# A change to a kernel

A Trainium2 kernel in Tile. Each change is traced through the code before it is run; then its result is given, and at the end why.

## The inputs

From the reference program:

~~~python
D_MODEL = 1024
BATCH = 1
SEQ = 512
DEPTH = 2
DEC_BATCH = 1
DEC_SEQ = 512
PAST_LEN = 128
N_MIXERS = 2
EXPAND = 2
D_INNER = EXPAND * D_MODEL
N_HEADS = 8
DA_HEAD_DIM = D_INNER // (2 * N_HEADS)
DA_V_DIM = 2 * DA_HEAD_DIM
DA_QK_WIDTH = 2 * N_HEADS * DA_HEAD_DIM
DA_IN = 2 * DA_QK_WIDTH + 2 * D_INNER
ROPE_THETA = 10000.0
Q_BLOCK = 128
RET_QK_DIM = D_MODEL // N_HEADS
RET_V_DIM = D_INNER // N_HEADS
RET_QK_WIDTH = N_HEADS * RET_QK_DIM
RET_IN = 2 * RET_QK_WIDTH + 2 * D_INNER
RET_CHUNK = 128
RET_ROT_BASE = 10000.0
N_ATTN_LAYERS = (DEPTH + 1) // 2
N_RET_LAYERS = DEPTH // 2
NORM_EPS = 1e-6
SUBLN_EPS = 1e-5
kernel_name = "diffattn_retnet_bidir_encoder"
_drawn_inputs = setup_inputs
def setup_inputs(seed: int = 0) -> dict:
    key = jax.random.key(seed)
    ks = jax.random.split(key, 16)
    f32 = jnp.float32
    base_decay = jnp.log(-jnp.log1p(-(2.0 ** (-5.0 - jnp.arange(N_HEADS, dtype=f32)))))
    return {
        "x_prompt": jax.random.normal(ks[0], (BATCH, SEQ, D_MODEL), f32),
        "x_sample": jax.random.normal(ks[1], (DEC_BATCH, DEC_SEQ, D_MODEL), f32),
        "norm_g": 1.0 + 0.02 * jax.random.normal(ks[2], (DEPTH, D_MODEL), f32),
        "da_w_in": jax.random.normal(ks[3], (N_ATTN_LAYERS, D_MODEL, DA_IN), f32) * D_MODEL ** -0.5,
        "da_lambda_q1": 0.1 * jax.random.normal(ks[4], (N_ATTN_LAYERS, DA_HEAD_DIM), f32),
        "da_lambda_k1": 0.1 * jax.random.normal(ks[5], (N_ATTN_LAYERS, DA_HEAD_DIM), f32),
        "da_lambda_q2": 0.1 * jax.random.normal(ks[6], (N_ATTN_LAYERS, DA_HEAD_DIM), f32),
        "da_lambda_k2": 0.1 * jax.random.normal(ks[7], (N_ATTN_LAYERS, DA_HEAD_DIM), f32),
        "da_subln_g": 1.0 + 0.02 * jax.random.normal(ks[8], (N_ATTN_LAYERS, DA_V_DIM), f32),
        "da_w_out": jax.random.normal(ks[9], (N_ATTN_LAYERS, D_INNER, D_MODEL), f32) * D_INNER ** -0.5,
        "ret_w_in": jax.random.normal(ks[10], (N_RET_LAYERS, D_MODEL, RET_IN), f32) * D_MODEL ** -0.5,
        "ret_decay_fwd": base_decay[None] + 0.1 * jax.random.normal(ks[11], (N_RET_LAYERS, N_HEADS), f32),
        "ret_decay_bwd": base_decay[None] + 0.1 * jax.random.normal(ks[12], (N_RET_LAYERS, N_HEADS), f32),
        "ret_subln_g": 1.0 + 0.02 * jax.random.normal(ks[13], (N_RET_LAYERS, RET_V_DIM), f32),
        "ret_w_out": jax.random.normal(ks[14], (N_RET_LAYERS, D_INNER, D_MODEL), f32) * D_INNER ** -0.5,
        "final_norm_g": 1.0 + 0.02 * jax.random.normal(ks[15], (D_MODEL,), f32),
    }
def setup_inputs(seed=0):
    import zlib
    import numpy as np
    out = dict(_drawn_inputs(seed))
    spreads = {}
    factors = {'da_lambda_q1': 6.61, 'da_subln_g': 5.263, 'ret_subln_g': 5.626, 'final_norm_g': 2.862}
    for name, (base, spread) in spreads.items():
        noise = np.random.default_rng([zlib.crc32(name.encode()), seed]).standard_normal(out[name].shape)
        drawn = base * np.exp(spread * noise) if base else spread * noise
        out[name] = __import__('jax').numpy.asarray(drawn.astype(out[name].dtype))
    for name, factor in factors.items():
        out[name] = (out[name] * factor).astype(out[name].dtype)
    return out
~~~

## The kernel

This version passes the check below. Parts that the changes do not touch are left out, as marked.

~~~python
import itertools
import math
from contextlib import ExitStack
import concourse.bass as bass
import concourse.tile as tile
from concourse import mybir
from concourse._compat import with_exitstack
F32 = mybir.dt.float32
F32R = mybir.dt.float32r
AF = mybir.ActivationFunctionType
ALU = mybir.AluOpType
AX = mybir.AxisListType
P = 128
S = 512
D = 1024
KT = D // P
NT = S // P
NH = 8
NG = 2
DI = 2048
SC = P ** -0.5
EPS = 1e-6
SUB_EPS = 1e-5
LAMBDA_INIT = 0.8 - 0.6 * math.exp(-0.3 * 0)
MAN = [mybir.EngineType.PE, mybir.EngineType.DVE, mybir.EngineType.Activation, mybir.EngineType.Pool,
       mybir.EngineType.SP]
# ... lines 27 to 32 stand in the diff
BANK_OF = dict(P1="x", P6="x", P7="x", P4="x", P5="z", P3="z", P2="y")
OPENS = ("P1", "P5", "P2")
SEQ = ("P1", "P2", "P5", "P6", "P3", "P7", "P4")
class Buf:
    def __init__(self, plan, tag, bufs, make, at=None):
        self.tag, self.make, self.tile = tag, make, None
        self.ring = plan.rings.setdefault(tag, [])
        self.nth = len(self.ring)
        self.ring.append(self)
        self.bufs = bufs
        self.users, self.first = [], None
        self.at = at(self.nth % bufs) if at else None
        self.taken = False
    @property
    def t(self):
        if self.tile is None:
            self.tile = self.make(self.nth % self.bufs)
        return self.tile
    def __getitem__(self, at):
        return self.t[at]
class Plan:
    WINDOW = 24
    AFTER = dict(PE=0.2, DVE=0.12, ACT=0.13, POOL=0.13, SP=0.0)
# ... lines 56 to 63 stand in the diff
        for keys, writes in ((r, False), (w, True)):
            keys = [key if isinstance(key, tuple) else (key, None) for key in keys]
            for thing, part in keys:
                parts = self.state.setdefault(id(thing), {"thing": thing})
                if isinstance(thing, Buf):
                    if thing.nth + thing.bufs < len(thing.ring):
                        late = thing.ring[thing.nth + thing.bufs]
                        assert late.first is None, f"{thing.tag} {thing.nth} is used after its place was taken"
                    if thing.first is None:
                        assert writes, f"{thing.tag} is read before it is written"
                        thing.first = n
                        if thing.nth:
                            before = thing.ring[thing.nth - 1].first
                            assert before is not None, f"{thing.tag}: places are taken out of turn"
                            order.add(before)
                        if thing.nth >= thing.bufs:
                            preds.update(thing.ring[thing.nth - thing.bufs].users)
                        if thing.at:
                            lo, hi = thing.at
                            for b in [b for b in self.places if b.at[0] < hi and lo < b.at[1]]:
                                preds.update(b.users)
                                b.taken = True
                                self.places.remove(b)
                            self.places.append(thing)
                    elif thing.first != n:
                        assert not thing.taken, f"{thing.tag} {thing.nth} is used after its place was taken"
                        order.add(thing.first)
                    thing.users.append(n)
                for q, entry in parts.items():
                    if q == "thing" or not (part is None or q is None or q == part):
                        continue
                    if entry[0] is not None:
                        preds.add(entry[0])
                    if writes:
                        preds.update(entry[1])
                if writes:
                    if part is None:
                        for q in [q for q in parts if q != "thing"]:
                            del parts[q]
                    parts[part] = [n, []]
                else:
                    parts.setdefault(part, [None, []])[1].append(n)
# ... lines 106 to 111 stand in the diff
        ops = self.ops
        n_ops = len(ops)
        succs = [[] for _ in ops]
        for n, (_, _, preds, order, *_) in enumerate(ops):
            for p in preds + order:
                succs[p].append(n)
        late = [0.0] * n_ops
        recent = [0.0] * n_ops
        now = 0.0
        for n, op in enumerate(ops):
            if "PE" in op[0]:
                now = starts[n]
            recent[n] = now
        for n in range(n_ops - 1, -1, -1):
            costs, _, _, _, lands, kb, load = ops[n]
            cost = min(costs.values()) + lands + (1.0 if kb else 0.15)
            at = min((late[s] for s in succs[n]), default=None)
            at = recent[n] + 10.0 if at is None else at - cost
            late[n] = min(at, starts[n]) if "PE" in costs else at
        pe = [n for n in range(n_ops) if "PE" in ops[n][0]]
        place = {n: i for i, n in enumerate(pe)}
        left = [len(op[2]) + len(op[3]) for op in ops]
        ready = [0.0] * n_ops
# ... lines 135 to 142 left out
        def known(n):
            for e in ops[n][0]:
                heapq.heappush(soon[e], (ready[n], n))
# ... lines 146 to 148 left out
        while len(out) < n_ops:
            best = None
            for e in ENGINES:
                while soon[e] and (done[soon[e][0][1]] or soon[e][0][0] <= free[e]):
                    _, n = heapq.heappop(soon[e])
                    if not done[n]:
                        heapq.heappush(avail[e], (place[n] if e == "PE" else late[n], n))
# ... lines 156 to 158 left out
                if avail[e] and not (e == "PE" and avail[e][0][0] > head + self.WINDOW):
                    at = free[e]
                    if e == "SP" and ops[avail[e][0][1]][6] and avail[e][0][0] + drift - self.AHEAD > at:
# ... lines 162 to 164 left out
                elif soon[e]:
                    at = soon[e][0][0]
                if at is not None and (best is None or at < best[0]):
                    best = (at, e)
            assert best is not None, "stuck"
# ... lines 170 to 173 left out
            _, n = heapq.heappop(avail[e])
            costs, _, _, _, lands, kb, load = ops[n]
            done[n] = True
            begin[n] = at
            out.append((n, e))
            cost = costs[e]
            free[e] = at + cost
            end = at + cost + self.AFTER[e]
            if kb:
                bus = max(bus, at + cost) + kb / self.BUS
                end = max(at + cost + lands, bus + 2.0)
            if e == "PE":
                drift = at - starts[n]
                while head < len(pe) and done[pe[head]]:
                    head += 1
            for s in succs[n]:
                same = not kb and e in ops[s][0] and len(ops[s][0]) == 1
# ... lines 191 to 197 stand in the diff
        return out, begin, max(free.values())
    def issue(self, rounds=3):
        starts, now = {}, 0.0
        for n, op in enumerate(self.ops):
            if "PE" in op[0]:
                starts[n] = now
                now += op[0]["PE"]
        best = None
        for _ in range(rounds):
            out, begin, span = self.arrange(starts)
            if best is None or span < best[1]:
                best = (out, span, begin)
            starts = {n: begin[n] for n in starts}
        self.best = best
        for n, e in best[0]:
            costs, fn = self.ops[n][:2]
            if len(costs) > 1:
                fn(e)
            else:
                fn()
# ... lines 218 to 225 left out
):
# ... lines 227 to 229 left out
    plan = Plan()
# ... lines 231 to 234 left out
    pj = ctx.enter_context(tc.tile_pool(name="pj", bufs=1, space=bass.MemoryType.PSUM))
    sc = ctx.enter_context(tc.tile_pool(name="sc", bufs=1, space=bass.MemoryType.PSUM))
    dr = ctx.enter_context(tc.tile_pool(name="dr", bufs=1, space=bass.MemoryType.DRAM))
    SIZE = dict(ws=1024, raw=1024, st=1024, c=512, e=512, m=512, os=1024, on=256, og=256)
    places = {}
    cnt = [0]
    def view(pool, tag, i, size, shape, dt=F32):
        if size % 16 and pool in (cp, wk):
            pool = sm
        if (tag, i) not in places:
            places[tag, i] = pool.tile([P, size], F32, tag=f"{tag}{i}", name=f"{tag}_{i}", bufs=1)
        n = math.prod(shape[1:])
        t = places[tag, i][0:shape[0], 0:n]
# ... lines 248 to 251 left out
        elif len(shape) == 4:
# ... lines 253 to 258 left out
    def work(tag, shape, bufs, dt=F32, name=None):
        size = SIZE.get(tag, shape[1])
        return Buf(plan, tag, bufs, lambda i: view(wk, tag, i, size, shape, dt), lambda i: where(f"{tag}{i}"))
    arena = ar.tile([P, 18 * 1024 + 80], F32R, tag="arena", name="arena")
    def shaped(t, shape):
        if len(shape) == 3:
            return t.rearrange("p (a b) -> p a b", a=shape[1])
        if len(shape) == 4:
            return t.rearrange("p (a b c) -> p a b c", a=shape[1], b=shape[2])
        return t
    def slot(n, shape, dt=F32R, shift=0, tag=None):
        size = math.prod(shape[1:])
        at = None if n in (12, 13) or n >= 20 else n if n < 12 else n - 2
        if at is None:
            assert not shift
            return place(f"b{n}", shape, dt, 1024, cp)
        assert dt == F32R
        lo = 32 + at * 1024 + shift
        return Buf(plan, f"b{n}", 1, lambda i: shaped(arena[:, lo:lo + size], shape), lambda i: (lo, lo + size))
    def place(name, shape, dt=F32, size=1024, pool=None):
        cnt[0] += 1
        label, n = f"b_{cnt[0]}", math.prod(shape[1:])
        def make(i):
            t = (pool or wk).tile([P, size], dt, tag=name, name=label, bufs=1)
            return shaped(t[0:shape[0], 0:n], shape)
        return Buf(plan, name, 1, make, lambda i: where(name))
    def late(kind, i, shape, dt=F32):
# ... lines 286 to 292 stand in the diff
        return late(kind, i % len(LATE[kind]), shape, dt)
    cnt_of = {}
# ... lines 295 to 302 stand in the diff
        return work("ws", shape, WS_BUFS, F32R)
    def raw_t(shape):
        return work("raw", shape, 4)
    def st_t(shape, name="st"):
        return work("st", shape, 3, name=name)
    def c_t(name="c"):
        return work("c", [P, S], 4, name=name)
    def e_t(name="e"):
        return work("e", [P, S], 8, name=name)
    def m_t(name="m"):
        return work("m", [P, S], 4, name=name)
    def os_t(dt=F32R, name="os"):
        return work("os", [P, 2, S], 3, dt, name)
    def col(n=1, tag="col", bufs=4):
        return work(tag, [P, n], bufs)
    BUFS = dict(pj=3, sc=2, o=2, tp=1, x0=1, x1=1, y=1, z=1)
    BANKS = dict(pj=0, sc=3, o=5, tp=7, x0=0, x1=7, y=1, z=2)
    def bank(tag, name=None):
        first = BANKS[tag]
        def make(i):
            n = first + i
            return view(pj if n < 3 else sc, "bank", n, S, [P, S])
        return Buf(plan, tag, BUFS[tag], make, lambda i: where(f"bank{first + i}"))
    def dram(shape, name):
        return dr.tile(shape, F32, tag=name, name=name)
    def run(gen):
        for _ in gen:
            pass
    def step(gen, n=1):
        for _ in range(n):
            next(gen, None)
    def act(n, fn, r, w):
        plan.op("ACT", 0.1 + 0.00083 * n, fn, r, w)
    def dve(n, fn, r, w):
        plan.op("DVE", 0.07 + 0.00104 * n, fn, r, w)
    def pool(n, fn, r, w):
        plan.op("POOL", 0.15 + 0.0024 * n, fn, r, w)
    def evac(n, out, src, scale, r, w, each=0.00115):
        def fn(e):
# ... lines 342 to 345 left out
        plan.op(dict(DVE=0.07 + each * n, ACT=0.1 + 0.00092 * n), 0, fn, r, w)
    def pe(cost, fn, r, w):
        plan.op("PE", cost, fn, r, w)
    def dma(out, in_, r, w, kb, eng=None):
        q = eng or nc.sync
        plan.op("SP" if eng is None else "ACT", 0.5, lambda: q.dma_start(out(), in_()), r, w, lands=2.0 + kb / 200.0,
                kb=kb, load=any(isinstance(k[0] if isinstance(k, tuple) else k, Buf) for k in w))
# ... lines 353 to 367 left out
    def gains():
        gps = bank("tp", "gps")
# ... lines 370 to 386 left out
    def make_b(layer, source):
# ... lines 388 to 398 left out
        def split_bank(name, k, ps, scale):
            parts(name, k, lambda out, r, w: plan.op(
# ... lines 401 to 412 left out
        two = [os_t(F32, "h") for _ in range(3)]
        h11 = [half(two[k // 2], k % 2) for k in range(4)]
        h21 = [whole(m_t("h")) for _ in range(4)]
# ... lines 416 to 421 left out
        t = [whole(e_t("h")), whole(e_t("h")), half(two[2], 0), half(two[2], 1)]
# ... lines 423 to 427 left out
        for k in range(4):
            ps, scale = source(1, 4 + k)
            scaled(t[k][0], ps, scale, t[k][0], [t[k][1]], [t[k][1]])
            split_bank("B22", k, ps, scale)
            split("T2", k, *t[k])
            sub(h11[k], t[k], h11[k])
            split("T3", k, *h11[k])
            yield
        for k in range(4):
            sub(h21[k], h21[k], t[k])
            split("T4", k, *h21[k])
            yield
    class Unit:
        def __init__(self, w, c0, kind, done, view=None):
            self.w, self.c0, self.kind, self.done = w, c0, kind, done
            self.view = view or (lambda r, i: r[:, :, i * P:(i + 1) * P])
# ... lines 444 to 449 stand in the diff
            if (i, k) not in self.x:
                c0 = self.c0 + (256 * i if self.wide else 0)
                r = slot(self.early + k, [P, 4, 256], F32) if self.early is not None else raw_t([P, 4, 256])
                src = self.w[k * S:(k + 1) * S, c0:c0 + 256].rearrange("(k p) c -> p k c", p=P)
                dma(lambda: r.t, lambda: src, [], [r], 512)
                if self.wide:
                    self.x[i, k] = ((lambda: r.t), r)
                else:
                    for n in range(2):
                        self.x[n, k] = ((lambda n=n: self.view(r.t, n)), r)
            return self.x[i, k]
        def like(self, t):
            if self.wide or len(self.x[0, 0][0]().shape) == 3:
                return t
            return t.rearrange("p k (j i) -> p k j i", j=2)
        def prep(self, op):
            x = self.take
            n = 256 if self.wide else P
            def combine(a, b, fn):
                t = st_t([P, 4, n])
                out = ((lambda: self.like(t.t)), t)
                dve(4 * n, lambda: nc.vector.tensor_tensor(out[0](), a[0](), b[0](), op=fn), [a[1], b[1]], [t])
# ... lines 472 to 474 left out
            elif op == "P2":
                src = x(0, 1)
            elif op == "P4":
                src = x(1, 1)
            elif op == "P5":
                src = self.s[1] = combine(x(1, 0), x(1, 1), ALU.add)
            elif op == "P6":
                src = self.s[2] = combine(self.s[1], x(0, 0), ALU.subtract)
            elif op == "P3":
                src = combine(x(0, 1), self.s[2], ALU.subtract)
            else:
                src = combine(x(0, 0), x(1, 0), ALU.subtract)
            if self.wide:
                a, b = ws_t([P, 4, n]), ws_t([P, 4, n])
                hi, lo = ((lambda: a.t), a), ((lambda: b.t), b)
            else:
                s = ws_t([P, 2, 4, n])
                hi, lo = ((lambda: s[:, 0]), (s, 0)), ((lambda: s[:, 1]), (s, 1))
            hi_of(4 * n, lambda: self.like(hi[0]()), src[0], [src[1]], [hi[1]])
            lo_of(4 * n, lambda: self.like(lo[0]()), src[0], lambda: self.like(hi[0]()), [src[1], hi[1]], [lo[1]])
            self.ops[op] = (hi, lo)
            if op == "P2" and self.early is not None:
                self.early, self.x = None, {}
        def product(self, op):
            which = BANK_OF[op]
# ... lines 500 to 506 stand in the diff
            def pair(ps):
                for k in range(4):
                    for i, (u, v) in enumerate(PASSES):
                        nc.tensor.matmul(
                            ps.t, a[u][0]()[:, k, :], bt[k][:, v, :], start=(opens and k == 0 and i == 0),
                            stop=(k == 3 and i == 2), skip_group_check=True)
            def wide(ps, t):
                for k in range(4):
                    for i, (u, v) in enumerate(PASSES):
                        nc.tensor.matmul(
                            ps[:, (t % 2) * 256:(t % 2) * 256 + 256], bt[k][:, v, t * P:(t + 1) * P],
                            a[u][0]()[:, k, :], start=(opens and t % 2 == 0 and k == 0 and i == 0),
                            stop=(k == 3 and i == 2), skip_group_check=True)
            if not self.wide:
                ps = self.banks[which][0]
                pe(2.79, lambda: pair(ps), reads, [ps])
                return
            for t in range(NT):
                ps = self.banks[which][t // 2]
                pe(1.43, lambda ps=ps, t=t: wide(ps, t), reads, [ps])
        def evac(self, op):
            n = 2 if self.wide else 1
            X, Z, Y = (self.banks.get(q) for q in "xzy")
            s = self.s
            def copies(banks):
                out = []
                for ps in banks:
# ... lines 534 to 537 left out
            def sums(banks, cs):
                out = []
                for ps, c in zip(banks, cs):
                    e = e_t()
                    dve(S, lambda e=e, ps=ps, c=c: nc.vector.tensor_tensor(e.t, ps.t, c.t, op=ALU.add), [ps, c], [e])
# ... lines 543 to 546 left out
            elif op == "P2":
                self.done(0, 0, sums(Y, s["c1"]), s, False)
            elif op == "P5":
                s["c5"] = copies(Z)
            elif op == "P6":
                s["c2"] = copies(X)
            elif op == "P3":
                self.done(0, 1, sums(Z, s["c2"]), s, False)
            elif op == "P7":
# ... lines 556 to 558 left out
    def rot_done(dst, tab, scaled):
        cos, sin = tab
        def mul(out, a, t, psum):
# ... lines 562 to 564 left out
            elif psum:
# ... lines 566 to 575 left out
        def done(i, g, tiles, s, psum):
# ... lines 577 to 580 left out
            a, m1, m2 = s["b0", g], m_t(), m_t()
            mul(m1, a, cos, False)
            mul(a, a, sin, False)
            mul(m2, x, sin, psum)
            if psum:
                m3 = m_t()
                mul(m3, x, cos, psum)
            else:
                m3 = x
                mul(x, x, cos, psum)
            dve(S, lambda: nc.vector.tensor_tensor(m1.t, m1.t, m2.t, op=ALU.subtract), [m1, m2], [m1])
            store(g, 0, m1)
            dve(S, lambda: nc.vector.tensor_tensor(a.t, a.t, m3.t, op=ALU.add), [a, m3], [a])
            store(g, 1, a)
        return done
    def gate_done(dst, gc):
        def done(i, g, tiles, s, psum):
# ... lines 598 to 601 left out
            dve(S, lambda: nc.vector.scalar_tensor_tensor(out.t, th.t, 1.0, x.t, op0=ALU.add, op1=ALU.mult),
# ... lines 603 to 616 left out
    def product_order(units):
        a, b, c = units[:3]
        out = [(u, op) for op in SEQ[:2] for u in (a, b, c)]
        out += [(u, op) for op in SEQ[2:-1] for u in (a, b)]
        out += [(c, "P5"), (a, "P4"), (c, "P6"), (b, "P4"), (c, "P3"), (c, "P7")]
        tail = (c, "P4")
        for u in units[3:]:
            out += [(u, "P1"), tail]
            out += [(u, op) for op in SEQ[1:-1]]
            tail = (u, "P4")
        return out + [tail]
    def projections(units, early):
        units[2].early = early
        order = product_order(units)
        ready = 0
        for n, (u, op) in enumerate(order):
            while ready < len(order):
                v, p = order[ready]
                if sum(w.n_ws for w, _ in order[n:ready]) + v.n_ws > WS_BUFS:
                    break
                v.prep(p)
                ready += 1
            u.product(op)
            u.evac(op)
            yield
    def norm_stats(o, scale_col=None):
        ss, rs = col(tag="css"), col(tag="crs")
        extra = [scale_col[1]] if scale_col else []
        def square():
            if scale_col is None:
                nc.scalar.activation(o[:, 256:512], o[:, 0:256], AF.Square, accum_out=ss.t)
# ... lines 648 to 657 stand in the diff
    def norm_apply(o, rr):
        on = work("on", [P, 256], 2)
        act(300, lambda: nc.scalar.activation(on.t, o[:, 0:256], AF.Copy, scale=rr.t), [(o, 0), rr], [on])
        return on
    def turn_o(o, on):
        def fn():
            for e in range(2):
                nc.tensor.transpose(o[:, 256 + e * P:256 + (e + 1) * P], on[:, e * P:(e + 1) * P], ident.t)
        pe(0.22, fn, [on, ident], [(o, 1)])
    def gate_o(o, sg, oT, t):
        og = work("og", [P, 2, P], 2)
        tok = slice(t * P, (t + 1) * P)
        dve(256, lambda: nc.vector.tensor_tensor(
            og.t, o[:, 256:512].rearrange("p (e c) -> p e c", e=2), sg[:, :, tok], op=ALU.mult), [(o, 1), sg], [og])
        hi_of(256, lambda: oT[0][:, :, tok], lambda: og.t, [og], [(oT[0], t)])
        lo_of(256, lambda: oT[1][:, :, tok], lambda: og.t, lambda: oT[0][:, :, tok], [og, (oT[0], t)], [(oT[1], t)])
# ... lines 674 to 693 left out
    def fill(n, lag=0):
        for _ in range(n):
            if len(todo) > lag:
                todo.pop(0)()
# ... lines 698 to 710 left out
    def out_step(w, h, g, t, i, o, last):
# ... lines 712 to 714 left out
        ps = bank("pj")
        u = wsn[h, i]
        def fn():
# ... lines 718 to 722 left out
        pe(1.39, fn, [(o[0], t), (o[1], t), *u], [ps])
        x = xN[g, t]
        half = x[:, i * S:(i + 1) * S]
        dve(S, lambda: nc.vector.tensor_tensor(half, ps.t, half, op=ALU.add), [ps, (x, i)], [(x, i)])
        if h == NH - 1:
            ss, jk = col(1, "ssf", 4), e_t("jk")
            act(S + 120, lambda: nc.scalar.activation(jk.t, half, AF.Square, accum_out=ss.t), [(x, i)], [jk, ss])
            halves.setdefault((g, t), []).append(ss)
            if i == 1:
                last(g, t)
    def owe(w, h, g, t, o, last):
        for i in range(2):
            owed[h, g] = owed.get((h, g), 0) + 1
            todo.append(lambda i=i: out_step(w, h, g, t, i, o, last))
    def settle(h, g):
        while owed.get((h, g)):
            fill(1)
    def row_norm(g, t):
        ss, r = halves.pop((g, t)), col(1, "rsf", 4)
        pool(60, lambda: nc.gpsimd.tensor_scalar(ss[1].t, ss[1].t, ss[0].t, D * EPS, op0=ALU.add, op1=ALU.add),
             ss, [ss[1]])
        pool(200, lambda: nc.gpsimd.tensor_tensor(r.t, ss[1].t, mhalf[:, 0:1], op=ALU.pow), [ss[1], mhalf], [r])
# ... lines 745 to 748 left out
    for layer in range(2):
        for h in range(NH):
            for g in range(NG):
                v_d[layer, h, g] = dram([2, P, NT * 256], f"v{layer}{h}{g}")
                g_d[layer, h, g] = dram([P, 2, S], f"g{layer}{h}{g}")
                for which in range(2):
                    if layer == 0 or h % 2 == 0:
                        qk_d[layer, which, h, g] = dram([2, P, 2, S], f"qk{layer}{which}{h}{g}")
# ... lines 757 to 770 left out
    def units1(tab):
        ropes = [Unit(w1, which * DI + h * 256, "pair",
                      rot_done({g: qk_d[0, which, h, g] for g in range(NG)}, tab, which == 0), half_view)
                 for h in range(NH) for which in range(2)]
# ... lines 775 to 780 left out
    def units2(tab2):
        ropes = [Unit(w2, which * D + h * P, "pair",
                      rot_done({g: qk_d[1, which, h, g] for g in range(NG)}, tab2, which == 1), parity_view)
                 for h in range(0, NH, 2) for which in range(2)]
# ... lines 785 to 805 left out
    TURN = itertools.cycle(["tp", "o", "sc", "o", "sc"])
    def x_norm(g, t):
        ss, r = col(1, "ssf", 4), col(1, "rsf", 4)
        jk = slot(14 + t, [P, D])
        x = xnat[g, t]
        if (g, t) in ((0, 1), (0, 3)):
            dve(D, lambda: nc.vector.tensor_tensor_reduce(
                jk.t, x.t, x.t, scale=1.0, scalar=0.0, op0=ALU.mult, op1=ALU.add, accum_out=ss.t), [x], [jk, ss])
        else:
            act(1250, lambda: nc.scalar.activation(jk.t, x.t, AF.Square, accum_out=ss.t), [x], [jk, ss])
        pool(60, lambda: nc.gpsimd.tensor_scalar(ss.t, ss.t, 1.0 / D, EPS, op0=ALU.mult, op1=ALU.add), [ss], [ss])
        pool(200, lambda: nc.gpsimd.tensor_tensor(r.t, ss.t, mhalf[:, 0:1], op=ALU.pow), [ss, mhalf], [r])
        evac(D, lambda: x.t, lambda: x.t, lambda: r.t, [x, r], [x], 0.00058)
    def x_source(layer, tiles, turn):
        def source(g, k):
            ps = bank(turn(g), "xtp")
            xs_ = [tiles[g, t] for t in range(NT)]
            def fn():
                for t in range(NT):
                    nc.tensor.transpose(ps[:, t * P:(t + 1) * P], xs_[t][:, k * P:(k + 1) * P], ident.t)
            pe(0.44, fn, [ident] + xs_, [ps])
# ... lines 827 to 831 left out
    step(made, 8)
    proj = projections(first_units, 12)
    step(proj, 3)
    for t in range(NT):
        x_norm(1, t)
    step(made, 4)
    step(proj, 3)
    run(made)
    run(proj)
# ... lines 841 to 849 left out
        dve(P, lambda i=i: nc.vector.tensor_tensor(
            lp[:, i, :], lv.t.rearrange("p a s -> p (a s)")[:, 2 * i * P:(2 * i + 1) * P],
            lv.t.rearrange("p a s -> p (a s)")[:, (2 * i + 1) * P:(2 * i + 2) * P], op=ALU.mult), [lv], [(lp, i)])
    ls, neglam, lr = const([P, 2], "ls"), const([P, 1], "neglam"), const([P, 2, NH], "lr")
    dve(256, lambda: nc.vector.tensor_reduce(ls.t, lp.t, op=ALU.add, axis=AX.X), [lp], [ls])
    act(2, lambda: nc.scalar.activation(ls.t, ls.t, AF.Exp), [ls], [ls])
    dve(2, lambda: nc.vector.tensor_tensor(neglam.t, ls[:, 1:2], ls[:, 0:1], op=ALU.subtract), [ls], [neglam])
    dve(2, lambda: nc.vector.tensor_scalar(neglam.t, neglam.t, -LAMBDA_INIT, None, op0=ALU.add), [neglam], [neglam])
# ... lines 858 to 862 left out
    st = [{} for _ in tiles]
    def fetch1(h, g):
        for j in range(2):
            for which in range(2):
                qk[h, g, j, which] = load_qk((qk_d[0, which, h, g], j), 4 * which + 2 * g + j, 16 * which)
        vt[h, g] = load_v(v_d[0, h, g], 8 + 2 * g)
        sg[h, g] = load_sg(g_d[0, h, g])
    def scores(i):
        h, g, t = tiles[i]
        st[i]['s'] = []
        for j in range(2):
            s = bank("sc")
            q, k = qk[h, g, j, 0], qk[h, g, j, 1]
            def fn(s=s, q=q, k=k):
                for n, (a, b) in enumerate(PASSES):
                    nc.tensor.matmul(s.t, q[:, a, t * P:(t + 1) * P], k[:, b, :], start=(n == 0), stop=(n == 2))
            pe(0.7, fn, [q, k], [s])
            st[i]['s'].append(s)
    def row_max(i):
        st[i]['nm'] = []
        for s in st[i]['s']:
            m = col(tag="nm")
            dve(S, lambda s=s, m=m: nc.vector.tensor_reduce(m.t, s.t, op=ALU.max, axis=AX.X, negate=True), [s], [m])
            st[i]['nm'].append(m)
    def exps(i):
        p = slot(12 + i % 2, [P, 2, S], F32)
        sm = col(2, "sm")
# ... lines 890 to 894 left out
    def combine(i):
        p, sm = st[i]['p'], st[i]['sm']
        rc, cc = col(2, "rc", 6), col(tag="cc")
# ... lines 898 to 900 left out
        dve(S, lambda: nc.vector.scalar_tensor_tensor(
            p[:, 0, :], p[:, 1, :], cc.t, p[:, 0, :], op0=ALU.mult, op1=ALU.add), [p, cc], [p])
        st[i]['rc'] = rc
    def transp(i):
        p = st[i]['p']
        tp = bank("tp", "tpa")
        def fn():
            for j in range(NT):
                nc.tensor.transpose(tp[:, j * P:(j + 1) * P], p[:, 0, j * P:(j + 1) * P], ident.t)
        pe(0.44, fn, [p, ident], [tp])
        aT = slot(14 + i % 2, [P, 2, S], F32R, 32)
        hi_of(S, lambda: aT[:, 0, :], lambda: tp.t, [tp], [(aT, 0)])
        lo_of(S, lambda: aT[:, 1, :], lambda: tp.t, lambda: aT[:, 0, :], [tp, (aT, 0)], [(aT, 1)])
        st[i]['aT'] = aT
    def av(i):
        h, g, t = tiles[i]
        aT, v = st[i]['aT'], vt[h, g]
        o = bank("o")
        def fn():
# ... lines 920 to 925 left out
        pe(1.44, fn, [aT, *v], [(o, 0)])
# ... lines 927 to 937 left out
    def finished(g, t):
# ... lines 939 to 942 left out
        if (g, t) == (0, NT - 1):
            todo.extend([lambda: step(made, 1)] * 8)
# ... lines 945 to 950 left out
    made = make_b(1, x_source(1, xN, lambda g: next(TURN) if g else "pj"))
    for i in range(N + 3):
        at(scores, i, N)
        at(row_max, i, N)
        at(exps, i, N)
        at(combine, i, N)
        fill(1, LAG)
        at(transp, i - 1, N)
        fill(1, LAG)
        at(turned, i - 3, N)
        at(av, i - 2, N)
        if i < N and i % 4 == 2 and i > 4:
            nh, ng = tiles[i][0:2]
            if ng == 1 and nh + 1 < NH:
                fetch1(nh + 1, 0)
            elif ng == 0 and nh > 0:
                fetch1(nh, 1)
    while todo:
        fill(1)
# ... lines 970 to 979 stand in the diff
    Fs, aTs, os_, ons = {}, {}, {}, {}
    def fetch2(b):
        h, g = blocks[b]
        for which in range(2):
            t = qk[b, which] = late("qk"[which] + str(b % 2), 0, [P, 2, S], F32R)
            src = qk_d[1, which, h - h % 2, g]
            dma(lambda t=t: t.t.bitcast(F32), lambda src=src: src[h % 2], [src], [t], 512)
        vt[b] = []
        for a in range(2):
            t = late(f"v{b % 2}", a, [P, NT, 256], F32R)
            src = v_d[1, h, g]
            dma(lambda a=a, t=t: t.t.bitcast(F32), lambda a=a, src=src: src[a].rearrange("p (t e) -> p t e", t=NT),
                [src], [t], 512)
            vt[b].append(t)
    def fetch_sg(b):
        t = sg[b] = late(f"sg{b % 2}", 0, [P, 2, S])
        src = g_d[(1, *blocks[b])]
        dma(lambda: t.t, lambda: src[:], [src], [t], 512)
    def decay(h):
# ... lines 999 to 1003 left out
            mid.t, Fd[:, 384:512], 0.0, lr[:, 0, h:h + 1], op0=ALU.max, op1=ALU.mult), [(Fd, 1), lr], [mid])
        dve(P, lambda: nc.vector.tensor_scalar(
            mid2.t, Fd[:, 384:512], 0.0, lr[:, 1, h:h + 1], op0=ALU.min, op1=ALU.mult), [(Fd, 1), lr], [mid2])
        dve(P, lambda: nc.vector.tensor_tensor(mid.t, mid.t, mid2.t, op=ALU.add), [mid, mid2], [mid])
        act(384, lambda: nc.scalar.activation(Fd[:, 0:384], Fd[:, 0:384], AF.Exp, scale=lr[:, 1, h:h + 1]),
            [lr, (Fd, 0)], [(Fd, 0)])
        act(384, lambda: nc.scalar.activation(Fd[:, 512:896], Fd[:, 512:896], AF.Exp, scale=lr[:, 0, h:h + 1]),
            [lr, (Fd, 2)], [(Fd, 2)])
        act(P, lambda: nc.scalar.activation(Fd[:, 384:512], mid.t, AF.Exp), [mid], [(Fd, 1)])
        Fs[h] = Fd
    def score2(b, j):
        h, g = blocks[b]
        s = bank("sc", "s2")
        q, k = qk[b, 0], qk[b, 1]
        def fn():
# ... lines 1019 to 1025 stand in the diff
        hi_of(S, lambda: aT[:, 0, :], lambda: t1.t, [t1], [(aT, 0)])
        lo_of(S, lambda: aT[:, 1, :], lambda: t1.t, lambda: aT[:, 0, :], [t1, (aT, 0)], [(aT, 1)])
        aTs[b, j] = aT
    def av2(b, t):
        o = bank("o")
        a_, v_ = [aTs[b, j] for j in range(NT)], vt[b]
        def fn():
            n = 0
            for u, v in PASSES:
                for j in range(NT):
                    nc.tensor.matmul(o[:, 0:256], a_[j][:, u, t * P:(t + 1) * P], v_[v][:, j, :],
                                     start=(n == 0), stop=(n == 11))
                    n += 1
        pe(1.44, fn, [*a_, *v_], [(o, 0)])
        os_[b, t] = o
        ons[b, t] = norm_apply(o, norm_stats(o))
    def final_norm(g, t):
        r = row_norm(g, t)
        for i in range(2):
            x, at = xh[g, t], slice(i * S, (i + 1) * S)
            dve(S, lambda i=i, x=x, at=at: nc.vector.scalar_tensor_tensor(
                x[:, at], x[:, at], r.t, fin[i].t, op0=ALU.mult, op1=ALU.mult), [(x, i), r, fin[i]], [(x, i)])
            dma(lambda at=at: ys[g][0, t * P:(t + 1) * P, at], lambda x=x, at=at: x[:, at], [(x, i)], [], 256)
    W_AT = {op: i for i, op in enumerate(SEQ)}
    A_AT = dict(P5=0, P6=1, P3=2, P7=3)
# ... lines 1051 to 1058 stand in the diff
        e, i, tag = dict(P1=(0, 0, "wa"), P5=(0, 1, "wa"), P6=(1, 1, "wa"), P4=(1, 0, "wa"),
                         P2=(1, 0, "wb"), P3=(1, 1, "wb"), P7=(0, 1, "wb"))[op]
        if op in ("P1", "P2", "P3"):
            t = wa[tag] = late(tag, 0, [P, 2, S])
            dma(lambda: t.t, lambda: w_block(p, e, i), [], [t], 512)
        else:
            t = wa[tag]
            dma_add(lambda: t.t, lambda: w_block(p, e, i), [t], [t], 512)
        hi, lo = (late("w", 2 * W_AT[op] + a, [P, 2, S], F32R) for a in range(2))
        hi_of(1024, lambda: hi.t, lambda: t.t, [t], [hi])
        lo_of(1024, lambda: lo.t, lambda: t.t, lambda: hi.t, [t, hi], [lo])
        wop[op] = (hi, lo)
    def gate2(b, t):
        o, sg_ = os_[b, t], sg[b]
        r = t % ROWS
        here = slice(r * P, (r + 1) * P)
        if r == 0:
            R_[b, t // 2] = turns("R", [P, 2, 256])
# ... lines 1077 to 1081 left out
        if t == 0:
            AB[b] = turns("AB", [P, 8, P], F32R)
# ... lines 1084 to 1091 left out
        sums = turns("S4", [P, 4, 256])
        o22 = O2[b] = turns("O", [P, 2, 256], F32R)
# ... lines 1094 to 1103 left out
        for r in range(ROWS):
            t_ = AS[b, r] = turns("AS", [P, 8, P], F32R)
# ... lines 1106 to 1110 left out
    def out2(p, g, r, op):
        two = [4 * p + 2 * g + i for i in range(2)]
        which = BANK_OF[op]
        opens = op in OPENS
        if opens:
            banks[which, r] = bank("x%d" % r if which == "x" else which)
        ps, (hi, lo) = banks[which, r], wop[op]
# ... lines 1118 to 1120 left out
        elif op == "P4":
            A = [O2[b] for b in two]
            pick = (lambda t, u: t[:, u, r * P:(r + 1) * P])
        else:
            A = [AS[b, r] for b in two]
            pick = (lambda t, u: t[:, 4 * u + A_AT[op]])
        def fn():
# ... lines 1128 to 1130 left out
                    nc.tensor.matmul(ps.t, pick(A[i], u), (hi, lo)[v][:, i, :], start=(opens and n == 0),
                                     stop=(n == 5), skip_group_check=True)
                    n += 1
        pe(1.39, fn, [*A, hi, lo], [ps])
        if p < LASTP:
            if (g, r) == (1, 1):
                w_split(p + 1, op)
            evac_add(g, r, op, ps)
        else:
            evac_last(g, r, op, ps)
    def add_to(g, t, i, src, r):
        dma_add(lambda: x_d[g, t][:, i * S:(i + 1) * S], src, r, [(x_d[g, t], i)], 256)
    kept = {}
    def evac_add(g, r, op, ps):
        def copy(scale):
            c = work("c", [P, S], 3)
# ... lines 1147 to 1153 stand in the diff
            kept[op] = copy(1.0 if op == "P1" else -1.0)
        elif op == "P2":
            put(kept["P1"], ALU.add, r, 0)
        elif op == "P3":
            put(kept["P6"], ALU.subtract, r, 1)
# ... lines 1159 to 1169 stand in the diff
        if len(halves[g, t]) == 2:
            final_norm(g, t)
    def evac_last(g, r, op, ps):
        for t, i, alu in dict(P1=[(r, 0, ALU.add)], P2=[(r, 0, ALU.add)], P5=[(2 + r, 1, ALU.subtract)],
                              P6=[(r, 1, ALU.subtract)], P3=[(r, 1, ALU.subtract)],
                              P7=[(2 + r, 1, ALU.subtract)], P4=[(2 + r, 0, ALU.add)])[op]:
            x, at = xh[g, t], slice(i * S, (i + 1) * S)
            dve(S, lambda: nc.vector.tensor_tensor(x[:, at], x[:, at], ps.t, op=alu), [ps, (x, i)], [(x, i)])
            if op in ("P2", "P3", "P7", "P4"):
                half_sum(g, t, i)
    def take_x(g):
        for n, t in enumerate((0, 2, 1, 3)):
            x = xh[g, t] = late("x", 4 * g + n, [P, D])
            for i in range(2):
                dma(lambda x=x, i=i: x[:, i * S:(i + 1) * S], lambda t=t, i=i: x_d[g, t][:, i * S:(i + 1) * S],
                    [(x_d[g, t], i)], [(x, i)], 256)
    def owe2(p, g):
        rows = [[(r, op) for op in SEQ] for r in range(ROWS)]
        order = rows[0][:-1] + rows[1][:1] + rows[0][-1:] + rows[1][1:]
        if p == LASTP:
            take_x(g)
        for r, op in order:
            todo.append(lambda r=r, op=op: out2(p, g, r, op))
    fetch2(0)
    fetch2(1)
    decay(0)
    fin = [const([P, S], n) for n in ("cos", "sin")]
    for i in range(2):
        dma(lambda i=i: fin[i].t,
            lambda i=i: final_norm_g.rearrange("(o n) -> o n", o=1)[0:1, i * S:(i + 1) * S].partition_broadcast(P),
            [], [fin[i]], 256)
        act(S, lambda i=i: nc.scalar.activation(fin[i].t, fin[i].t, AF.Copy, scale=math.sqrt(D)), [fin[i]], [fin[i]])
    tiles2 = [(b, t) for b in range(NB) for t in range(NT)]
# ... lines 1203 to 1214 stand in the diff
                if t == 0 and blocks[b + 1][1] == 0:
                    decay(blocks[b + 1][0])
                score2(b + 1, t)
                if t == 1:
                    fetch_sg(b + 1)
            if i % 8 != 7:
                fill(1)
            av2(b, t)
            if t == 3 and b + 2 < NB:
                fetch2(b + 2)
        if i % 8 or i == N2:
            fill(1)
        if 0 <= i - 1 < N2:
            b1, t1 = tiles2[i - 1]
            turn_o(os_[b1, t1], ons[b1, t1])
            gate2(b1, t1)
            if b1 % 2 and t1 == 3:
# ... lines 1232 to 1234 left out
    with tc.manual_schedule(engines=set(MAN)):
        plan.issue()
# ... lines 1237 to 1267 left out
    for i, (shape, dtype) in enumerate(_OUTS):
# ... lines 1269 to 1275 left out
~~~

## The check

Each version is built for the chip and then run in the instruction-level simulator with its race detector on. The run must end, and the outputs must be finite and agree with the reference within bounds. A version can fail by a data race, a semaphore race, a deadlock, NaN or inf, wrong values, a read of memory that it has not written, or a refusal by the build. The simulator fills memory that was never written with NaN and refuses most reads of bytes that still belong to an earlier tile. Tile gives a tile its slot at its first write; tiles of one tag take their slots in the order in which the code first writes them, while other ready work may be reordered; a deadlock over slots is found when the kernel is built.

## Change 1, to the kernel above

~~~diff
--- before.py
+++ after.py
@@ -27,6 +27,7 @@
 ENGINES = ("PE", "ACT", "DVE", "POOL", "SP")
 PASSES = ((0, 0), (0, 1), (1, 0))
 WS_BUFS = 7
+LEFT = 4
 LAG = 4
 B_OF = dict(P1="B11", P2="B21", P5="T1", P6="T2", P3="B22", P7="T3", P4="T4")
 B_SLOT = dict(B11=0, B21=4, T1=8, T2=12, B22=16, T3=20, T4=24)
@@ -56,8 +57,8 @@
     BUS = 380.0
     AHEAD = 15.0
     def __init__(self):
-        self.rings, self.state, self.ops, self.places = {}, {}, [], []
-    def op(self, eng, cost, fn, r=(), w=(), lands=0.0, kb=0, load=False):
+        self.rings, self.state, self.ops, self.places, self.holds = {}, {}, [], [], {}
+    def op(self, eng, cost, fn, r=(), w=(), lands=0.0, kb=0, load=False, hold=0.0):
         n = len(self.ops)
         costs = eng if isinstance(eng, dict) else {eng: cost}
         preds, order = set(), set()
@@ -106,6 +107,8 @@
         preds.discard(n)
         order -= preds
         self.ops.append((costs, fn, sorted(preds), sorted(order), lands, kb, load))
+        if hold:
+            self.holds[n] = hold
         return n
     def arrange(self, starts):
         import heapq
@@ -191,7 +194,7 @@
                 after = at + cost if same else end
                 if n in ops[s][3]:
                     after = at
-                ready[s] = max(ready[s], after)
+                ready[s] = max(ready[s], after + self.holds.get(s, 0.0))
                 left[s] -= 1
                 if not left[s]:
                     known(s)
@@ -286,7 +289,7 @@
         name = LATE[kind][i]
         if isinstance(name, int):
             return slot(name, shape, dt)
-        return place(name, shape, dt, 512 if name[0] in "cm" else 1024)
+        return place(name, shape, dt, 512 if name[0] in "cme" else 1024)
     def turns(kind, shape, dt=F32):
         i = cnt_of.get(kind, 0)
         cnt_of[kind] = i + 1
@@ -295,8 +298,8 @@
     LATE = dict(q0=["raw0"], k0=["raw1"], v0=["raw2", "raw3"], aT0=["st0", "st1", "st2", "os0"], sg0=["os1"], F0=["os2"],
                 aT1=[0, 1, 2, 3], k1=[4], q1=[5], v1=[6, 7], AB=[8, 9, 10], sg1=[12], F1=[13], wa=[20], wb=[21], S4=[22],
                 w=[11, 14, 15, 16, 17, 18, 19, "ws5", "ws6", 23, 24, 25, 26, 27],
-                AS=["ws0", "ws1", "ws2", "ws3", "ws4"], O=["m0", "m1", "m2"], R=["m3", "c3"],
-                x=[20, 21, "raw0", "raw1", "raw2", "raw3", "os1", "os2"])
+                AS=["ws0", "ws1", "ws2", "ws3", "ws4"], O=["m1", "m2", "m3"], rt=["e0", "e1", "e2"], out=["e3", "e4", "e5", "e6", "e7"], R=["m0", "c3"],
+                x=["raw0", "raw1", 20, 21, "raw2", "raw3", "os1", "os2"])
     def const(shape, tag, dt=F32):
         return Buf(plan, tag, 1, lambda i: view(cp, tag, i, math.prod(shape[1:]), shape, dt), lambda i: where(tag))
     def ws_t(shape):
@@ -444,6 +447,7 @@
             self.wide = kind == "wide"
             self.n_ws = 2 if self.wide else 1
             self.early = None
+            self.z = "sc"
             self.ops, self.x, self.s = {}, {}, {}
             self.banks = {}
         def take(self, i, k):
@@ -500,7 +504,7 @@
             n_banks = 2 if self.wide else 1
             opens = op in OPENS
             if opens:
-                self.banks[which] = [bank(dict(x="pj", z="sc", y="o")[which], which) for _ in range(n_banks)]
+                self.banks[which] = [bank(dict(x="pj", z=self.z, y="o")[which], which) for _ in range(n_banks)]
             a, b = self.ops.pop(op), B_OF[op]
             bt = [Bop[b, k] for k in range(4)]
             reads = [q[1] for q in a] + bt
@@ -648,10 +652,12 @@
             else:
                 nc.scalar.activation(o[:, 256:512], o[:, 0:256], AF.Square, scale=scale_col[0](), accum_out=ss.t)
         act(550, square, [(o, 0)] + extra, [(o, 1), ss])
+        if scale_col is None:
+            pool(200, lambda: nc.gpsimd.tensor_scalar(
+                rs.t, ss.t, 256 * SUB_EPS, -0.5, op0=ALU.add, op1=ALU.pow), [ss], [rs])
+            return rs
         pool(60, lambda: nc.gpsimd.tensor_scalar(ss.t, ss.t, 256 * SUB_EPS, None, op0=ALU.add), [ss], [ss])
         pool(200, lambda: nc.gpsimd.tensor_tensor(rs.t, ss.t, mhalf[:, 0:1], op=ALU.pow), [ss, mhalf], [rs])
-        if scale_col is None:
-            return rs
         rr = col(tag="crr")
         pool(40, lambda: nc.gpsimd.tensor_tensor(rr.t, rs.t, scale_col[0](), op=ALU.mult), [rs] + extra, [rr])
         return rr
@@ -970,10 +976,11 @@
     tab2 = load_tab(rot_tab)
     second_units = units2(tab2)
     step(made, 4)
+    second_units[-1].z = "tp"
     proj = projections(second_units, 12)
     step(proj, 6)
     run(made)
-    run(proj)
+    step(proj, 7 * len(second_units) - 6 - LEFT)
     blocks = [(2 * p + i, g) for p in range(NH // 2) for g in range(NG) for i in range(2)]
     NB = len(blocks)
     qk, vt, sg, oT = {}, {}, {}, {}
@@ -1019,7 +1026,7 @@
             for i, (u, v) in enumerate(PASSES):
                 nc.tensor.matmul(s.t, k[:, u, j * P:(j + 1) * P], q[:, v, :], start=(i == 0), stop=(i == 2))
         pe(0.7, fn, [q, k], [s])
-        t1 = e_t("rt")
+        t1 = turns("rt", [P, S])
         F = Fs[h]
         dve(S, lambda: nc.vector.tensor_tensor(t1.t, s.t, F[:, 384 - P * j:896 - P * j], op=ALU.mult), [s, F], [t1])
         aT = late(f"aT{b % 2}", j, [P, 2, S], F32R)
@@ -1051,8 +1058,8 @@
     ROWS, LASTP = 2, NH // 2 - 1
     wop, R_, AB, AS, O2, xh, banks = {}, {}, {}, {}, {}, {}, {}
     wa = {}
-    def dma_add(out, in_, r, w, kb):
-        plan.op("POOL", 1.0, lambda: nc.gpsimd.dma_start(out(), in_(), accum_op=ALU.add), r, w, lands=5.5, kb=kb)
+    def dma_add(out, in_, r, w, kb, hold=5.0):
+        plan.op("POOL", 1.0, lambda: nc.gpsimd.dma_start(out(), in_(), accum_op=ALU.add), r, w, lands=5.5, kb=kb, hold=hold)
     def w_block(p, e, i):
         return wo2[p * S:(p + 1) * S, i * S:(i + 1) * S].rearrange("(h e p) c -> p h e c", h=2, e=2)[:, :, e, :]
     def w_split(p, op):
@@ -1147,7 +1154,7 @@
             act(S, lambda: nc.scalar.activation(c.t, ps.t, AF.Copy, scale=scale), [ps], [c])
             return c
         def put(c, alu, t, i):
-            e = e_t("out")
+            e = turns("out", [P, S])
             dve(S, lambda: nc.vector.tensor_tensor(e.t, c.t, ps.t, op=alu), [c, ps], [e])
             add_to(g, t, i, lambda: e.t, [e])
         if op in ("P1", "P5", "P6"):
@@ -1159,11 +1166,11 @@
         elif op == "P7":
             put(kept["P5"], ALU.subtract, 2 + r, 1)
         else:
-            e = e_t("out")
+            e = turns("out", [P, S])
             act(S, lambda: nc.scalar.copy(e.t, ps.t), [ps], [e])
             add_to(g, 2 + r, 0, lambda: e.t, [e])
     def half_sum(g, t, i):
-        ss, jk, x = col(1, "ssf", 4), e_t("jk"), xh[g, t]
+        ss, jk, x = col(1, "ssf", 4), turns("out", [P, S]), xh[g, t]
         act(S + 120, lambda: nc.scalar.activation(jk.t, x[:, i * S:(i + 1) * S], AF.Square, accum_out=ss.t),
             [(x, i)], [jk, ss])
         halves.setdefault((g, t), []).append(ss)
@@ -1203,12 +1210,15 @@
     N2 = len(tiles2)
     owed.clear()
     fetch_sg(0)
-    for op in SEQ:
-        w_split(0, op)
     for j in range(NT):
         score2(0, j)
-    paid = 0
     for i in range(N2 + 2):
+        if i < LEFT:
+            step(proj)
+        elif i == LEFT:
+            run(proj)
+            for op in SEQ:
+                w_split(0, op)
         if i < N2:
             b, t = tiles2[i]
             if b + 1 < NB:
~~~

### Trace

1. Hunks in order.
- `LEFT = 4`.
- `holds` in `Plan`: a delay added to `ready[s]`.
- `place` sizes tags starting with "e" at 512.
- `LATE`: O to m1..m3, R to m0/c3, new rt (e0..e2) and out (e3..e7), x reordered.
- `Unit.z`: selects the bank tag for Z.
- `norm_stats`: add and pow fused in one Pool instruction when there is no scale column.
- Last second-layer unit uses `z = "tp"`, and four products of `proj` are left over.
- `score2`, `put`, `half_sum` and the P4 copy use `turns` instead of `e_t`.
- `dma_add` gets `hold=5.0`.
- The loop runs the left-over products at i=0..3 and all `w_split(0, op)` at i=4; `paid` goes.

2. Holds. `ready[s] = max(ready[s], after + self.holds.get(s, 0.0))` only raises a finite time. `left[s]` still counts every predecessor and `known(s)` still fires at zero. An operation without predecessors never sees the hold. `preds` and `order` are untouched, so no dependency is lost and no cycle is added.

3. Which products are left? `product_order` yields 7 per unit. `step(proj, 6)` plus `7*U - 6 - 4` leaves four. For the last unit the order is P1, the previous unit's P4, P2, P5, P6, P3, P7, P4. So P6 runs at i=0, P3 at i=1, P7 at i=2, P4 at i=3. `run(proj)` at i=4 only finishes the generator.

4. Is the last unit narrow? With `z = "tp"` and `BUFS` tp=1, a wide unit would open two tp buffers, and the evacuation of P5 would read the first after the second took its place, tripping the plan's assertion. The unit list is in left-out lines. Reading g_d as `[P, 2, S]` with `gate_done` fits a narrow gate unit last; a rope unit would also need the cos and sin constants, which `fin` overwrites before the loop. The narrow case has `n_ws` = 1 and one Z bank, which is legal.

5. Do the left-over products still need raw, st or early slots already handed to q0, k0, v0, aT0? For narrow units `prep` runs ahead while the total is at most `WS_BUFS` = 7. At the sixth product from the end all remaining ops are prepared, before `fetch2(0)`. Their operands sit in ws0..ws6. AS (ws0..ws4) and w (ws5, ws6) come at i=4 or later: S4/O/AS belong to a block's completion, first after `gate2` with t1=3, i=4. This closes.

6. B operands. P6 reads T2 (b12..b15), P3 B22 (b16..b19), P7 T3 (b20..b23), P4 T4 (b24..b27). Taken early:
- `fetch2(1)`: slots 4..7, those of B21, finished by P2.
- aT1: slots 0..3, B11, finished at P1.
- AB: 8..10, T1, finished at P5.
- F1 = 13 by `decay(1)` at i=0: `step(proj)` stands first in that trip, so P6 is already recorded.
- sg1 = 12 at i=1: after P6.
- wa = 20, wb = 21 and the w slots at i=4: after P4 at i=3.
- S4 = 22 at i=4.
No reader is recorded after its slot is taken, and the overlap loop adds `preds.update(b.users)`, so the new write waits for the products.

7. PSUM. X of the last unit stays in one pj buffer (banks 0..2) through P4 at i=3; `todo` is empty until `owe2`, first at i=8, so no `bank("x0")` comes before. Z is bank 7, opened at P5 and read by P3's evacuation at i=1. Layer-two `score2` uses sc (banks 3, 4), `av2` uses o (5, 6). The next user of bank 7 is x1, after i=8. `run(made)` has ended before the last unit. Accumulation: P5 opens bank 7 with `start`, which per the Trainium skill clears the bank's bits; P3 adds. Nothing else writes that bank between. Closed.

8. m tiles. R takes m0 at i=1 in `gate2` (t=0). A later `m_t` user is P4. Does it land on m0? `make_b` takes 4 per layer, each rope 2+3=5 over 24 ropes = 120, so those totals are 0 mod 4. If the gate takes one per `done`, 16 units give 64 and the last unit uses m0, m1, m2, m3 for P2, P3, P7, P4. m0's last user is P2, before R. The gate's allocation stands in left-out lines 598-601, so this is conditional; it does explain the change of R from m3 to m0. O (m1..m3) comes at i=4.

9. c tiles. R's second place c3 is taken at i=3 in `gate2`, after P4's evacuation in the same trip. `evac_add` uses `work("c", [P, S], 3)`, c0..c2 only. Closed.

10. e tiles. Before the loop `score2(0, 0..3)` takes e0, e1, e2, e0 through `turns("rt", ...)`. A later `e_t` at index 0..2 would reuse a `places` tile whose tag had moved on. From printed lines P3 and P7 each take one through `sums`. If the gate also takes one per `done`, the left-over uses number 2+2+1 = 5, which is exactly e3..e7 when the total is 0 mod 8. rt has exactly the other three. The printed counts alone (two per `make_b`) leave 4 mod 8, so hidden allocations may decide it; lines 598-601 and 603-616 are left out.
out takes e3..e7 only in evacuations after i=8, after those uses. Five places with single short-lived tiles carry predecessors from their former users, the accumulating DMA's read included.

11. Place size. `place(..., 512 if name[0] in "cme" else 1024)` matches `SIZE["e"]` = 512 in wk, [P, S] = 512 values. No growth.

12. `norm_stats`. `(ss + 256*SUB_EPS) ** -0.5` in one Pool `tensor_scalar` over [P,1] SBUF columns: the same value as before, with mhalf as -0.5. Pool touches no PSUM here; `accum_out=ss.t` is ScalarE to SBUF. The plan records ss as read and rs as written. Pow already runs on Pool in `tensor_tensor`; the Trainium skill does not list pow for the scalar form.

13. x order. For g=0 the places are still raw0, raw1, 20, 21, only permuted. `take_x(0)` comes at i=56. q0/k0 of block 14 are last read by `score2(14, 3)` at i=55. wa/wb are last used in the 14 `todo` items owed at i=48: 13 fills from i=49 to 55 and the first at i=56 drain them before `owe2(3, 0)`. Closed.

14. `w_split(0, op)` at i=4 precedes the first `out2`, which needs an owed pair from i=8, so `wop` is filled. `fetch_sg(0)` reads `g_d[1,0,0]`; the left-over unit's stores are DRAM-tracked by key.

15. Weighing. No printed line shows a fault. The riskiest access is the late `e_t`/`m_t` against rt and R; a one-each gate gives exactly e3..e7 and m2, m3 after R, which matches the chosen lists, and the plan's asserts guard the rest. The remaining risk is a hidden count or the Pool pow form. The forecast is a pass.

Verdict before the run: it passes the check (chance of passing: 77 in 100).

### Result

The version was refused by the build.

~~~text
AssertionError: tensor_scalar on nc.gpsimd: op0=add and op1=pow must each be one of bypass, add, subtract, mult, max, min, is_equal, is_gt, is_ge, is_le, is_lt, the Pool engine's TENSOR_SCALAR op set (neuron-cc: NCC_IXCG966 "Instruction engine check failed (Pool)"; a bit-vector op pair is a Vector-engine-only form there, NCC_IBIR766). not_equal and the bit-vector ops run on nc.vector.tensor_scalar; divide, pow, mod and abs_max on neither engine's tensor_scalar
  line 1282, in kernel: trunk_kernel(tc, *args)
  line 1246, in trunk_kernel: plan.issue()
  line 220, in issue: fn()
  line 656, in <lambda>: pool(200, lambda: nc.gpsimd.tensor_scalar(
~~~

## Trying a fix

The message refuses `tensor_scalar on nc.gpsimd` with `op0=add and op1=pow`: each operation must be in the Pool engine's TENSOR_SCALAR set, which has add but not pow. Line 656 is the fused call that the change put into `norm_stats` for `scale_col is None`. `av2` reaches it through `norm_stats(o)`; `plan.issue()` at line 1246 only runs the recorded lambda, through `fn()` at line 220. Step 12 left this form open. The value needs an add by tensor_scalar and a pow by tensor_tensor with `mhalf`, the pair still used when a scale column is given. VectorE is no way out, since the message says that pow is on neither engine's tensor_scalar. The other printed pow calls are tensor_tensor, so the slip stands nowhere else in print.

~~~diff
--- before.py
+++ after.py
@@ -653,10 +653,8 @@
                 nc.scalar.activation(o[:, 256:512], o[:, 0:256], AF.Square, scale=scale_col[0](), accum_out=ss.t)
         act(550, square, [(o, 0)] + extra, [(o, 1), ss])
-        if scale_col is None:
-            pool(200, lambda: nc.gpsimd.tensor_scalar(
-                rs.t, ss.t, 256 * SUB_EPS, -0.5, op0=ALU.add, op1=ALU.pow), [ss], [rs])
-            return rs
         pool(60, lambda: nc.gpsimd.tensor_scalar(ss.t, ss.t, 256 * SUB_EPS, None, op0=ALU.add), [ss], [ss])
         pool(200, lambda: nc.gpsimd.tensor_tensor(rs.t, ss.t, mhalf[:, 0:1], op=ALU.pow), [ss, mhalf], [rs])
+        if scale_col is None:
+            return rs
         rr = col(tag="crr")
         pool(40, lambda: nc.gpsimd.tensor_tensor(rr.t, rs.t, scale_col[0](), op=ALU.mult), [rs] + extra, [rr])
~~~

Both calls are forms that the passing kernel used, and no new tile is taken, so the refusal goes. Reaching the lambda at line 656 shows that the plan's assertions on places held while it was recorded, and that `arrange` did not get stuck. The pair adds one operation per call, which shifts the order of issue, but predecessors still bind it. What remains is a fault hidden behind the refusal: an allocation, a race or a deadlock from the new `LATE` places or the late products. Chance of passing: 85 in 100.

The patched version deadlocked.

~~~text
DeadlockException: Deadlock detected!
Tile b_115_12994 (needed by I-12995, InstTensorTensor from kernel.py::1029) is waiting for a slot of tag 'e2' of pool 'wk' (bufs=1); all of that tag's slots are held by e_2_482.
If the tiles on a line above must be live at the same time, raise bufs= for their tag or give some of them another tag.
  line 1279, in kernel: with _tile.TileContext(nc) as tc:
~~~

### A second try, on top of the first

The first fault is gone; the refusal hid this deadlock. The write at line 1029, the tensor_tensor in `score2`, needs b_115, a fresh tile of tag e2 made by `place` for the new `rt` list. Its only slot is held by e_2, the tile that `view` keeps in `places` for every `e_t` of index 2. `score2(0, 2)` is recorded before the left-over products run; likely one of their `e_t` calls, or a gate's in left-out lines, falls on index 2. The plan puts it after b_115, yet it reuses e_2, which then cannot be released. The move of `rt` into e0..e2 ahead of those products sets it off. A returning use needs its own tile. Choosing other places would rest on hidden counts. R on m0 and c3 also puts tiles of `place` on tags that have kept tiles.

~~~diff
--- before.py
+++ after.py
@@ -262,5 +262,11 @@
     def work(tag, shape, bufs, dt=F32, name=None):
         size = SIZE.get(tag, shape[1])
-        return Buf(plan, tag, bufs, lambda i: view(wk, tag, i, size, shape, dt), lambda i: where(f"{tag}{i}"))
+        def make(i):
+            if tag not in ("c", "m", "e"):
+                return view(wk, tag, i, size, shape, dt)
+            cnt[0] += 1
+            t = wk.tile([P, size], dt, tag=f"{tag}{i}", name=f"w_{cnt[0]}", bufs=1)
+            return shaped(t[0:shape[0], 0:math.prod(shape[1:])], shape)
+        return Buf(plan, tag, bufs, make, lambda i: where(f"{tag}{i}"))
     arena = ar.tile([P, 18 * 1024 + 80], F32R, tag="arena", name="arena")
     def shaped(t, shape):
~~~

Each c, m and e buffer now gets its own tile at its first write. `where` lets the plan order that write after the users of the previous holder, `rt` and R included, so each release precedes the next claim. Tags, slots and sizes of 512 stay, so the space total does not grow. Risks are a hidden helper that relies on the kept tile, a partly written buffer whose read is now refused, and a further deadlock on another tag. Chance of passing: 77 in 100.

The patched version passed the check.

The run confirms that separate tiles for the c, m and e buffers of `work` end the deadlock; it was not run on a chip. The patch cures the fault and gives up the fused pow of the change. That index 2 falls to a left-over product, and that b_115 belongs to `score2(0, 2)`, are guesses at left-out lines. No run tested c and m alone. The kept tiles of ws, raw, st and os have the same form.

## Why change 1 failed

The deciding rule is the message's own: legality on the Pool engine is judged per instruction form, and pow is not in the set for `tensor_scalar`. Before the change `norm_stats` took its pow through `tensor_tensor` with `mhalf`, which the build accepts.

The second fault has another rule. A tile that takes a slot of a one-slot tag waits for the last use of the tile that holds it, and a use that itself waits for the newcomer closes a cycle. `view` hands out one kept tile per tag and index, while `place` makes a new one of the same tag. The plan orders `Buf` objects by place and adds the right predecessors, but it does not see that a later `work` buffer returns to the old tile. Before the change `rt`, `out` and `jk` all came from `e_t`, so the printed lines put no tile of `place` between two uses of a kept e tile.

On a chip. The build refuses this version, so no program exists and nothing reaches a chip.

The trace in hindsight. Step 12 went wrong. It checked the value, memory and reads, and noted that pow "already runs on Pool in `tensor_tensor`". It then moved on, so legality in one instruction form was carried to another without support. Step 15 reduced it to a remaining risk.

The printed code held the clue. Every other printed pow, in `norm_stats`, `row_norm` and `x_norm`, is a `tensor_tensor` against the `mhalf` tile. The Pool `tensor_scalar` before each one uses only add or mult, although two ops fit in it, as `row_norm` and `x_norm` show.

Step 10 named the second fault as a mechanism, a later `e_t` that "would reuse a `places` tile whose tag had moved on", and left it to hidden counts. It also counted an e tile for P7 "from printed lines", although the evacuation of P7 stands in left-out lines 556-558. The favourable count was then taken as the likely one in step 15, and the deadlock speaks against it.

Step 15 also claimed too much with "the plan's asserts guard the rest". A late `e_t` or `m_t` is a new `Buf`, so at a place that `rt` or `R` had taken, `Plan.op` would add predecessors and mark the other buffer as taken. An assert fires only if that other buffer is used again afterwards, and each `rt` buffer is used only inside its own `score2` call. The recording asserts did hold in the first run, which reached `plan.issue()`, and the deadlock still followed once the pow was mended. In the patched version `work` makes a fresh tile for c, m and e, so those predecessors are enough.

To carry over. When a change fuses two Pool instructions into one `tensor_scalar`, check each op against the set allowed for that instruction form on that engine. A pow accepted in `tensor_tensor` does not make it legal there. When a change moves buffers onto tags that also have kept tiles, check that no kept tile is used again after a new tile takes its slot.
